# A change to a kernel

A Trainium2 kernel in Tile for eight cores. Each change is traced through the code before it is run; then its result is given, and at the end why.

## The inputs

From the reference program:

~~~python
D_MODEL = 2048
BATCH = 1
SEQ = 512
DEPTH = 1
SGU_WIDTH = D_MODEL
SGU_GROUPS = 8
SGU_GROUP_DIM = SGU_WIDTH // SGU_GROUPS
SGU_CHUNK = 128
GLA_HEADS = 4
GLA_KEY_WIDTH = D_MODEL // 2
GLA_VALUE_WIDTH = D_MODEL
GLA_HEAD_K = GLA_KEY_WIDTH // GLA_HEADS
GLA_HEAD_V = GLA_VALUE_WIDTH // GLA_HEADS
GLA_GATE_RANK = 16
GLA_GATE_TEMP = 16.0
GLA_CHUNK = 64
PEER_HEADS = 8
PEER_N_KEYS = 128
PEER_N_EXPERTS = PEER_N_KEYS * PEER_N_KEYS
PEER_QUERY_DIM = 256
PEER_HALF = PEER_QUERY_DIM // 2
PEER_TOPK = 16
PEER_TOKEN_BLOCK = 64
EPS = 1e-6
IN_SPLIT_SIZES = (SGU_WIDTH, SGU_WIDTH,
                  GLA_KEY_WIDTH, GLA_KEY_WIDTH,
                  GLA_VALUE_WIDTH, GLA_VALUE_WIDTH,
                  GLA_GATE_RANK,
                  D_MODEL, D_MODEL)
IN_WIDTH = sum(IN_SPLIT_SIZES)
kernel_name = "hybrid_sgu_gla_peer_block"
_drawn_inputs = setup_float32
def setup_float32(seed: int = 0) -> dict:
    key = jax.random.key(0)
    ks = jax.random.split(key, 20)
    f32 = jnp.float32
    L, D = DEPTH, D_MODEL
    def nrm(k, shape, scale):
        return jax.random.normal(k, shape, f32) * scale
    return {
        "x": jax.random.normal(ks[0], (BATCH, SEQ, D), f32),
        "g_mix": 1.0 + nrm(ks[1], (L, D), 0.02),
        "w_in": nrm(ks[2], (L, D, IN_WIDTH), D ** -0.5),
        "w_s": nrm(ks[3], (L, SGU_GROUPS, SGU_CHUNK, SGU_CHUNK), SGU_CHUNK ** -0.5),
        "b_s": 1.0 + nrm(ks[4], (L, SGU_GROUPS, SGU_CHUNK), 0.02),
        "ln_v_g": 1.0 + nrm(ks[5], (L, SGU_WIDTH), 0.02),
        "ln_v_b": nrm(ks[6], (L, SGU_WIDTH), 0.02),
        "w_alpha_up": nrm(ks[7], (L, GLA_GATE_RANK, GLA_KEY_WIDTH), GLA_GATE_RANK ** -0.5),
        "b_alpha": nrm(ks[8], (L, GLA_KEY_WIDTH), 0.02),
        "gla_norm_g": 1.0 + nrm(ks[9], (L, GLA_HEAD_V), 0.02),
        "w_branch_a": nrm(ks[10], (L, SGU_WIDTH, D), SGU_WIDTH ** -0.5),
        "w_branch_b": nrm(ks[11], (L, GLA_VALUE_WIDTH, D), GLA_VALUE_WIDTH ** -0.5),
        "w_out": nrm(ks[12], (L, D, D), D ** -0.5),
        "g_ffn": 1.0 + nrm(ks[13], (L, D), 0.02),
        "w_query": nrm(ks[14], (L, D, PEER_HEADS * PEER_QUERY_DIM), D ** -0.5),
        "sub_keys": nrm(ks[15], (L, PEER_HEADS, 2, PEER_N_KEYS, PEER_HALF), PEER_HALF ** -0.5),
        "expert_u": nrm(ks[16], (L, PEER_N_EXPERTS, D), D ** -0.5),
        "expert_v": nrm(ks[17], (L, PEER_N_EXPERTS, D), D ** -0.5),
        "g_final": 1.0 + nrm(ks[18], (D,), 0.02),
    }
def setup_float32(seed=0):
    import zlib
    import numpy as np
    out = dict(_drawn_inputs(seed))
    spreads = {}
    factors = {'g_mix': 3.481,
     'b_s': 8.0,
     'ln_v_g': 8.0,
     'ln_v_b': 8.0,
     'b_alpha': 8.0,
     'gla_norm_g': 8.0,
     'g_ffn': 8.0,
     'w_query': 6.018,
     'sub_keys': 6.024,
     'expert_u': 6.629,
     'expert_v': 5.993,
     'g_final': 2.841}
    for name, (base, spread) in spreads.items():
        noise = np.random.default_rng([zlib.crc32(name.encode()), seed]).standard_normal(out[name].shape)
        drawn = base * np.exp(spread * noise) if base else spread * noise
        out[name] = __import__('jax').numpy.asarray(drawn.astype(out[name].dtype))
    for name, factor in factors.items():
        out[name] = (out[name] * factor).astype(out[name].dtype)
    return out
def setup_inputs():
    return {k: jnp.asarray(v).astype(jnp.bfloat16) for k, v in setup_float32(0).items()}
~~~

## The kernel

This version passes the check below. Parts that the changes do not touch are left out, as marked.

~~~python
import random
from concourse import mybir
import concourse.bass as bass
from concourse.masks import make_identity
F32 = mybir.dt.float32
F16 = mybir.dt.float16
BF = mybir.dt.bfloat16
U32 = mybir.dt.uint32
ACT = mybir.ActivationFunctionType
ALU = mybir.AluOpType
AX = mybir.AxisListType
ALL = ("core_a", "core_b", "hbm")
GROUPS = [list(range(8))]
EPS = 1e-6
def input_shard_spec():
    return {
        "w_s": (None, ALL, None, None),
        "b_s": (None, ALL, None),
        "ln_v_g": (None, ALL),
        "ln_v_b": (None, ALL),
        "w_alpha_up": (None, None, ("core_a", "core_b")),
        "b_alpha": (None, ("core_a", "core_b")),
        "gla_norm_g": (None, "hbm"),
        "w_branch_a": (None, None, ALL),
        "w_branch_b": (None, None, ALL),
        "w_out": (None, None, ALL),
        "g_ffn": (None, ALL),
        "w_query": (None, None, ALL),
        "sub_keys": (None, ALL, None, None, None),
        "expert_u": (None, ALL, None),
        "expert_v": (None, ALL, None),
    }
PLAN = {
    "Lh": (0.375, 7.5, 7.6),
    "Ee": (2, 1, 1.5),
    "Ed": (4, 1, 1.5),
    "Ec": (2, 1, 1.5),
    "xt": (16, 0, 0),
    "xgT": (16, 0, 4),
    "junk": (4, 0, 0),
    "wqk": (8, 0, 1),
    "qkl": (2, 0, 1),
    "qkg": (16, 1, 1.4),
    "wal": (0.5, 0, 1),
    "wvav": (16, 0, 1.9),
    "wrau": (16, 1, 3),
    "wg": (16, 1, 4),
    "wab": (16, 2, 5),
    "wow": (8, 4.4, 6),
    "wq": (8, 6, 7),
    "xown": (2, 3, 6),
    "ut0": (16, 4.6, 8.0),
# ... lines 53 to 73 left out
    "Bc": (4, 1, 1.5),
    "qf": (2, 1, 2),
    "kf": (2, 1, 1.5),
    "Ea": (4, 1, 2),
    "Eb": (4, 1, 1.5),
    "qd64": (4, 1, 2),
    "kinv": (4, 1, 2),
    "q64h": (1, 1, 2),
    "q128": (2, 1, 2),
    "ke64": (1, 1, 2),
    "ke128": (2, 1, 2),
    "keT": (2, 1, 2),
    "v": (2, 1.9, 2),
    "attm": (1, 2, 2),
    "St": (2, 2, 2),
    "Sh": (2, 2, 2),
    "of": (4, 2, 3),
    "gv": (4, 1.9, 2),
    "vl": (4, 2, 2),
    "vln": (2, 2, 3),
    "gu": (4, 2, 3),
    "sr": (4, 2, 3),
    "og": (2, 2, 3),
    "sgu": (2, 2, 3),
    "ogT": (2, 2, 4),
    "sguT": (2, 2, 4),
    "gsc": (2, 4, 4),
    "gsc2": (2, 4, 4),
    "th": (4, 4, 5),
    "oTg": (16, 3, 5),
    "sgTg": (16, 3, 4.5),
    "m1": (4, 4.5, 5),
    "m2": (2, 5, 5),
    "mloc": (2, 5, 6),
    "mT": (16, 5, 6),
    "x2f": (4, 6, 7.5),
    "sq": (2, 6, 6.5),
    "x2g": (2, 6, 6.5),
    "x2t": (4, 7.4, 7.6),
    "x2r": (4, 7.5, 10),
    "x2gT": (16, 6, 7),
    "h2T": (16, 7, 8.9),
    "qT": (2, 7, 7),
    "sc": (4, 7, 7.4),
    "sc2": (4, 7, 7.4),
    "cand": (4, 7, 7.4),
    "cand2": (4, 7, 7.4),
    "eq": (4, 7, 7.4),
    "lsT": (6, 7.5, 7.55),
    "Ls": (0.75, 7.5, 8),
    "AB0": (2, 7.6, 8.5),
    "AB1": (2, 7.6, 8.5),
    "AB2": (2, 7.6, 8.5),
    "AB3": (2, 7.6, 8.5),
    "Gs": (16, 7.6, 8.5),
    "G": (16, 7.7, 8.9),
    "actg": (16, 7.1, 9),
    "V0": (16, 7.1, 9),
    "V1": (16, 8.2, 9),
    "V2": (16, 8.2, 9),
    "V3": (16, 8.4, 9),
    "pt0": (4, 9, 10),
    "pt1": (4, 9, 10),
    "rd0": (4, 9, 10),
    "rd1": (4, 9, 10),
    "fa0": (1, 9, 10),
    "fa1": (1, 9, 10),
    "fj": (1, 9, 10),
    "fo0": (1, 9, 10),
# ... lines 143 to 146 left out
def _place_in(order):
    off, placed = {}, []
    for n, (kb, a, b) in order:
        size = (int(kb * 1024) + 31) // 32 * 32
        for c in [0] + sorted(o + s for o, s, _, _ in placed):
            if all(c + size <= o or o + s <= c or b < a2 or b2 < a for o, s, a2, b2 in placed):
                off[n] = c
                placed.append((c, size, a, b))
                break
    return off, max(o + s for o, s, _, _ in placed)
def _place(plan):
    rng = random.Random(1)
    best = None
    for trial in range(150):
        w = 0.0 if trial == 0 else 1.0
        order = sorted(plan.items(), key=lambda t: (-t[1][0] * (1 + w * rng.random()), t[1][1]))
        got = _place_in(order)
        if best is None or got[1] < best[1]:
            best = got
    return best
def kernel(tc, ins, outs):
    nc = tc.nc
    off, total = _place(PLAN)
    with (
        tc.sbuf_pool(name="cst", bufs=1) as cp,
        tc.sbuf_pool(name="big", bufs=1) as bp,
        tc.psum_pool(name="mm", bufs=4) as pmm,
        tc.psum_pool(name="tr", bufs=2) as ptr,
        tc.psum_pool(name="ms", bufs=2) as pms,
    ):
        _body(tc, nc, ins, outs[0], off, cp, bp, pmm, ptr, pms)
def _pad(shape, dt):
    n = 512 if dt == F32 else 1024
    for d in shape[2:]:
        n //= d
    return [128, n] + list(shape[2:])
class _InOrder:
    def __init__(self, tc, engine):
        self._tc, self._engine, self._last = tc, engine, None
    def __getattr__(self, name):
        call = getattr(self._engine, name)
        def issue(*args, **kw):
            one = call(*args, **kw)
            if self._last is not None:
                self._tc.add_manual_dep(
                    one.ins, self._last, mybir.DependencyInfo(mybir.DependencyClass.NoSync, mybir.DependencyReason.DATA), reason="issue order"
                )
            self._last = one.ins.name
            return one
        return issue
def _body(tc, nc, ins, out, off, cp, bp, pmm, ptr, pms):
    V, S, T, Y = (_InOrder(tc, e) for e in (nc.vector, nc.scalar, nc.tensor, nc.sync))
    P = nc.gpsimd
    def big(name, shape, dt):
        return bp.tile(list(shape), dt, name=name, offset=off[name])
    def cst(name, shape, dt):
        return cp.tile(list(shape), dt, name=name)
    def mm_ps(shape=(128, 512)):
        return pmm.tile(list(shape), F32, name="mmp", padded_shape=_pad(shape, F32))
    def ms_ps(shape, dt=F32):
        return pms.tile(list(shape), dt, name="msp", padded_shape=_pad(shape, dt))
    def tr_ps(shape, dt):
        return ptr.tile(list(shape), dt, name="trp", padded_shape=_pad(shape, dt))
    def act(out_, in_, func, **kw):
        return S.activation(out=out_, in_=in_, func=func, **kw)
    def tt(eng, out_, a, b, op):
        return eng.tensor_tensor(out=out_, in0=a, in1=b, op=op)
    def stt(out_, a, s, b, op0, op1, **kw):
        return V.scalar_tensor_tensor(out=out_, in0=a, scalar=s, in1=b, op0=op0, op1=op1, **kw)
    def ts(eng, out_, a, s1, op0, s2=None, op1=None):
        if op1 is None:
            return eng.tensor_scalar(out=out_, in0=a, scalar1=s1, scalar2=None, op0=op0)
        return eng.tensor_scalar(out=out_, in0=a, scalar1=s1, scalar2=s2, op0=op0, op1=op1)
    def after(one, prev):
        tc.add_manual_dep(one.ins, prev.ins.name, mybir.DependencyInfo(mybir.DependencyClass.NoSync, mybir.DependencyReason.DATA), reason="issue order")
    def gather(dst, src, pat, sizes=None):
        with tc.collective(replica_groups=GROUPS, shared_outs=[dst], sems=1) as cc:
            (rv,) = cc.sems
            inc = cc.remote_dma_broadcast_einops(dst, src, remote_sem=rv, repeat=pat, sizes=sizes)
            cc.wait_inc(rv, inc, acquire=[dst])
    def alltoall(dst, src, pat, sizes=None):
        with tc.collective(replica_groups=GROUPS, shared_outs=[dst], sems=1) as cc:
            (rv,) = cc.sems
            inc = cc.remote_dma_broadcast_einops(dst, src, remote_sem=rv, rearrange=pat, sizes=sizes)
            cc.wait_inc(rv, inc, acquire=[dst])
    def behind(one, prev):
        tc.add_manual_dep(one.ins, prev.ins.name, mybir.DependencyInfo(mybir.DependencyClass.Sync, mybir.DependencyReason.DATA), reason="load order")
    pid = nc.partition_id()
    xt = big("xt", (128, 4, 2048), BF)
    xsrc = ins["x"][0].rearrange("(a p) d -> p a d", p=128)
    w_in = ins["w_in"][0].rearrange("(a p) n -> p a n", p=128)
    wqk = big("wqk", (128, 16, 256), BF)
    gmr = cst("gmr", (16, 128), BF)
    S.dma_start(out=gmr[:], in_=ins["g_mix"][0].rearrange("(a p) -> a p", p=128))
    wup = cst("wup", (16, 256), BF)
    S.dma_start(out=wup[:], in_=ins["w_alpha_up"][0])
    ba_b = cst("ba_b", (2, 128), BF)
    S.dma_start(out=ba_b[:], in_=ins["b_alpha"][0].rearrange("(a p) -> a p", p=128))
    def load_x(c):
        Y.dma_start(out=xt[:, :, c * 512:(c + 1) * 512], in_=xsrc[:, :, c * 512:(c + 1) * 512])
    def load_qk(c):
        ks = slice(c * 4, c * 4 + 4)
        Y.dma_start(out=wqk[:, ks, 0:128], in_=w_in[:, ks, bass.ds(4096 + pid * 128, 128)])
        Y.dma_start(out=wqk[:, ks, 128:256], in_=w_in[:, ks, bass.ds(5120 + pid * 128, 128)])
    for load, c in ((load_x, 0), (load_qk, 0), (load_x, 1), (load_qk, 1), (load_x, 2), (load_x, 3), (load_qk, 2), (load_qk, 3)):
        load(c)
    wal = big("wal", (128, 16, 16), BF)
    Y.dma_start(out=wal[:], in_=w_in[:, :, 10240:10256])
    wvav = big("wvav", (128, 16, 512), BF)
    for c in range(2):
        ks = slice(c * 8, c * 8 + 8)
        Y.dma_start(out=wvav[:, ks, 0:256], in_=w_in[:, ks, bass.ds(6144 + pid * 256, 256)])
        Y.dma_start(out=wvav[:, ks, 256:512], in_=w_in[:, ks, bass.ds(2048 + pid * 256, 256)])
    idb = cst("idb", (128, 128), BF)
    make_identity(nc, idb[:])
    idh = cst("idh", (128, 128), F16)
    V.tensor_copy(idh[:], idb[:])
    idf = cst("idf", (128, 128), F32)
    V.tensor_copy(idf[:], idb[:])
    id2 = cst("id2", (128, 128), BF)
    ts(V, id2[:], idb[:], 2.0, ALU.mult)
    onesf = cst("onesf", (128, 128), F32)
    V.memset(onesf[:], 1.0)
    onesb = cst("onesb", (128, 1), BF)
    V.memset(onesb[:], 1.0)
    onesh = cst("onesh", (128, 128), F16)
# ... lines 273 to 277 left out
    iota = cst("iota", (128, 128), F16)
    P.iota(iota[:], pattern=[[1, 128]], base=0, channel_multiplier=0, allow_small_or_imprecise_dtypes=True)
    iot16 = cst("iot16", (128, 16), F16)
    P.iota(iot16[:], pattern=[[1, 16]], base=0, channel_multiplier=0, allow_small_or_imprecise_dtypes=True)
    msk = cst("msk", (128, 128), F32)
    P.affine_select(out=msk[:], in_=onesf[:], pattern=[[1, 128]], compare_op=ALU.is_ge, fill=0.0, base=0, channel_multiplier=-1)
# ... lines 284 to 294 left out
    V.tensor_copy(gmix[:], gmp[:])
    xgT = big("xgT", (128, 16, 512), F16)
    qkp = [mm_ps() for _ in range(2)]
    def rows_up(c):
        tp = tr_ps((128, 2, 512), BF)
        for j in range(2):
            k = 2 * c + j
            for i in range(4):
                T.transpose(tp[:, j, i * 128:(i + 1) * 128], xt[:, i, k * 128:(k + 1) * 128], idb[:])
        for j in range(2):
            k = 2 * c + j
            ts(V, xgT[:, k], tp[:, j], gmix[:, k:k + 1], ALU.mult)
    def qk_up(c):
        for k in range(2 * c, 2 * c + 2):
            for n in range(2):
                T.matmul(qkp[n][:], lhsT=wqk[:, k, n * 128:(n + 1) * 128], rhs=xgT[:, k], start=(k == 0), stop=(k == 15))
    rows_up(0)
    rows_up(1)
    for c in range(4):
        qk_up(c)
        rows_up(c + 2)
    rows_up(6)
    rows_up(7)
    for c in range(4, 8):
        qk_up(c)
    junk = big("junk", (128, 512), BF)
    ssp4 = cst("ssp4", (128, 4, 4), F32)
    for c in range(4):
        for i in range(4):
            act(junk[:], xt[:, i, c * 512:(c + 1) * 512], ACT.Square, accum_out=ssp4[:, i, c:c + 1])
    ssx = cst("ssx", (128, 4), F32)
    V.tensor_reduce(out=ssx[:], in_=ssp4[:], axis=AX.X, op=ALU.add)
    rsx = cst("rsx", (128, 4), F32)
    ts(V, ssx[:], ssx[:], 1.0 / 2048, ALU.mult, EPS, ALU.add)
    tt(P, rsx[:], ssx[:], negh[:], ALU.pow)
    hrsx = cst("hrsx", (128, 4), F32)
    ts(V, hrsx[:], rsx[:], 0.5, ALU.mult)
    rbc = cst("rbc", (128, 512), F32)
    bap = ms_ps((128, 2), BF)
    T.transpose(bap[:], ba_b[:], idb[0:2, 0:2])
    ba = cst("ba", (128, 2), F32)
    V.tensor_copy(ba[:], bap[:])
    qkl = big("qkl", (128, 2, 512), F16)
    qkg = big("qkg", (128, 8, 2, 512), F16)
    alp = ms_ps((16, 64))
    mine = bass.ds(nc.tensor.partition_id() * 64, 64)
    for k in range(16):
        T.matmul(alp[:], lhsT=wal[:, k], rhs=xgT[:, k, mine], start=(k == 0), stop=(k == 15))
    all_ = cst("all_", (16, 64), F32)
    ts(V, qkl[:, 0], qkp[0][:], 1.0 / 64, ALU.mult)
    act(qkl[:, 1], qkp[1][:], ACT.Copy, scale=1.0 / 64)
    V.tensor_copy(all_[:], alp[:])
    alg = cst("alg", (16, 8, 64), F32)
    with tc.collective(replica_groups=GROUPS, shared_outs=[alg[:], qkg[:]], sems=2) as cc:
        inc0 = cc.remote_dma_broadcast_einops(alg[:], all_[:], remote_sem=cc.sems[0], repeat="R p f -> S p R f")
        inc1 = cc.remote_dma_broadcast_einops(qkg[:], qkl[:], remote_sem=cc.sems[1], repeat="R p a f -> S p R a f")
        cc.wait_inc(cc.sems[0], inc0, acquire=[alg[:]])
        cc.wait_inc(cc.sems[1], inc1, acquire=[qkg[:]])
    lam = big("lam", (128, 2, 512), F32)
    lamn = big("lamn", (128, 2, 512), F32)
    Bc = big("Bc", (128, 8, 128), F32)
    pvv = []
    got = []
    alT = cst("alT", (16, 512), F16)
    def row_scales():
        ps = ms_ps((128, 512))
        for i in range(4):
            dg = cst(f"dga{i}", (128, 128), F32)
            ts(V, dg[:], idf[:], rsx[:, i:i + 1], ALU.mult)
            T.matmul(ps[:, i * 128:(i + 1) * 128], lhsT=onesf[:], rhs=dg[:], start=True, stop=True)
        V.tensor_copy(rbc[:], ps[:])
        got.append(tt(V, alT[:], alg[:].rearrange("p r f -> p (r f)"), rbc[0:16], ALU.mult))
    def v_tile(i):
        ps = mm_ps()
        for k in range(16):
            T.matmul(ps[:], lhsT=xgT[:, k, i * 128:(i + 1) * 128], rhs=wvav[:, k], start=(k == 0), stop=(k == 15))
            if i == 0 and k == 2:
                row_scales()
            if i == 0 and k in (10, 12):
                log_gate((k - 10) // 2)
        return ps
    def log_gate(d):
        zp = ms_ps((128, 512))
        T.matmul(zp[:], lhsT=wup[:, d * 128:(d + 1) * 128], rhs=alT[:], start=True, stop=True)
        act(lam[:, d], zp[:], ACT.Abs, bias=ba[:, d:d + 1])
        ts(V, lamn[:, d], zp[:], ba[:, d:d + 1], ALU.add, 0.0, ALU.min)
    pvv.append(v_tile(0))
    act(lam[:], lam[:], ACT.Exp, scale=-1.0)
    act(lam[:], lam[:], ACT.Ln, bias=1.0)
    pv = nc.vector.partition_id()
    pair = bass.ds((pv // 2) * 2, 2)
    qf = big("qf", (128, 8, 128), F16)
    kf = big("kf", (128, 8, 128), F16)
    rb2 = rbc[:].unsqueeze(1).to_broadcast([128, 2, 512])
    for d in range(2):
        tt(V, lamn[:, d], lamn[:, d], lam[:, d], ALU.subtract)
        V.tensor_tensor_scan(out=Bc[:, 4 * d:4 * d + 4].rearrange("p a b -> p (a b)"),
                             data0=rmask[:].rearrange("p a b -> p (a b)"), data1=lamn[:, d],
                             initial=0.0, op0=ALU.mult, op1=ALU.add)
    SC = 1.0 / 16
    Ea = big("Ea", (128, 8, 128), F32)
    Eb = big("Eb", (128, 8, 128), F32)
    Ec = big("Ec", (128, 8, 64), F32)
# ... lines 398 to 406 left out
    tt(V, Ee[:], Bc[:, :, 64:128], Bc[:, :, 63:64].to_broadcast([128, 8, 64]), ALU.subtract)
    act(Ea[:], Bc[:], ACT.Exp, scale=SC)
    act(Eb[:, :, 0:64], Bc[:, :, 0:64], ACT.Exp, scale=-SC)
    act(Eb[:, :, 64:128], Ee[:], ACT.Exp, scale=-SC)
    stt(qf[:].rearrange("p (d i) t -> p d (i t)", d=2), qkg[:, pair, 0], 4.0, rb2, ALU.mult, ALU.mult)
    stt(kf[:].rearrange("p (d i) t -> p d (i t)", d=2), qkg[:, pair, 1], 64.0, rb2, ALU.mult, ALU.mult)
    tt(P, Ec[:], Bc[:, :, 63:64].to_broadcast([128, 8, 64]), Bc[:, :, 0:64], ALU.subtract)
    tt(P, Ed[:], Bc[:, :, 127:128].to_broadcast([128, 8, 128]), Bc[:], ALU.subtract)
    act(Ee[:], Ee[:], ACT.Exp, scale=SC)
    act(Ec[:], Ec[:], ACT.Exp, scale=SC)
    act(Ed[:], Ed[:], ACT.Exp, scale=SC)
    tt(V, kinv[:], kf[:], Eb[:], ALU.mult)
    tt(V, qd64[:, :, 0:64], qf[:, :, 0:64], Ea[:, :, 0:64], ALU.mult)
# ... lines 420 to 423 left out
    wrau = big("wrau", (128, 16, 512), BF)
    behind(Y.dma_start(out=wrau[:, :, 0:256], in_=w_in[:, :, bass.ds(8192 + pid * 256, 256)]), got[0])
    behind(Y.dma_start(out=wrau[:, :, 256:512], in_=w_in[:, :, bass.ds(pid * 256, 256)]), got[0])
    gng = cst("gng", (128, 256), BF)
    Y.dma_start(out=gng[:], in_=ins["gla_norm_g"][0:1, :].partition_broadcast(128))
    lng = cst("lng", (128, 256), BF)
    Y.dma_start(out=lng[:], in_=ins["ln_v_g"][0:1, :].partition_broadcast(128))
    lnb = cst("lnb", (128, 256), BF)
    Y.dma_start(out=lnb[:], in_=ins["ln_v_b"][0:1, :].partition_broadcast(128))
    wsr = cst("wsr", (128, 128), BF)
    Y.dma_start(out=wsr[:], in_=ins["w_s"][0, 0])
    bsr = cst("bsr", (1, 128), BF)
    Y.dma_start(out=bsr[:], in_=ins["b_s"][0])
    wg = big("wg", (128, 16, 512), BF)
    behind(Y.dma_start(out=wg[:, :, 0:256], in_=w_in[:, :, bass.ds(10256 + pid * 256, 256)]), got[0])
    behind(Y.dma_start(out=wg[:, :, 256:512], in_=w_in[:, :, bass.ds(12304 + pid * 256, 256)]), got[0])
    vv = big("v", (128, 4, 256), F16)
    gv = big("gv", (128, 4, 256), F32)
    bst = cst("bst", (128, 4, 6), F32)
    mv = cst("mv", (128, 4, 2), F32)
    for i in range(4):
        ps = pvv[0] if i == 0 else v_tile(i)
        act(vv[:, i], ps[:, 0:256], ACT.Copy, scale=rsx[:, i:i + 1])
        act(gv[:, i], ps[:, 256:512], ACT.Gelu, scale=rsx[:, i:i + 1])
        if i == 1:
            act(q64h[:], qd64[:, :, 64:128], ACT.Copy)
        V.bn_stats(out=bst[:, i], in_=gv[:, i])
        V.bn_aggr(out=mv[:, i], in_=bst[:, i])
    bsp = ms_ps((128, 2), BF)
    T.transpose(bsp[:, 0:1], bsr[:], idb[0:1, 0:1])
    bs = cst("bs", (128, 1), F32)
    V.tensor_copy(bs[:], bsp[:, 0:1])
    wsp = ms_ps((128, 128), BF)
    T.transpose(wsp[:], wsr[:], idb[:])
    wsc = cst("wsc", (128, 128), BF)
    V.tensor_copy(wsc[:], wsp[:])
# ... lines 460 to 464 left out
    def stage_u(j0, j1, prev=None):
        for j in range(j0, j1):
            us[j] = big(f"us{j}", (128, 2048), BF)
            ld = Y.dma_start(out=us[j][:], in_=usrc[j * 128:(j + 1) * 128, :])
            if prev is not None:
                behind(ld, prev)
    def turn_u(j0, j1):
        for e in range(j0, j1):
# ... lines 473 to 475 left out
            for hf in range(2):
                if hf == 0:
                    tp = pmm.tile([128, 8, 128], BF, name="mmp", padded_shape=_pad((128, 8, 128), BF))
                else:
                    tp = tr_ps((128, 8, 128), BF)
                for d in range(8):
                    dd = hf * 8 + d
                    T.transpose(tp[:, d], us[e][:, dd * 128:(dd + 1) * 128], idb[:])
                dst = ut[q][:, hf * 8:hf * 8 + 8, j * 128:(j + 1) * 128]
                if hf == 0:
# ... lines 486 to 501 left out
    vln = big("vln", (128, 4, 256), F16)
    def norm_a():
        got = V.tensor_reduce(out=lsr[:].rearrange("p a b -> p (a b)"), in_=lsg[:].rearrange("p r f -> p f r"), axis=AX.X, op=ALU.add)
        behind(Y.dma_start(out=wab[:, 0], in_=ins["w_branch_a"][0].rearrange("(a p) n -> p a n", p=128)), got)
        behind(Y.dma_start(out=wab[:, 1], in_=ins["w_branch_b"][0].rearrange("(a p) n -> p a n", p=128)), got)
        stage_u(0, 6, got)
        ts(V, lsr[:], lsr[:], 0.125, ALU.mult)
        V.tensor_copy(lmu[:], lsr[:, :, 0])
        tt(V, lvr[:], lmu[:], lmu[:], ALU.mult)
        tt(V, lvr[:], lsr[:, :, 1], lvr[:], ALU.subtract)
        ts(V, lvr[:], lvr[:], EPS, ALU.add)
        tt(P, lrs[:], lvr[:], negh[:], ALU.pow)
    def norm_b():
        stt(lms[:], lmu[:], -1.0, lrs[:], ALU.mult, ALU.mult)
        for i in range(4):
            act(vl[:, i], gv[:, i], ACT.Identity, scale=lrs[:, i:i + 1], bias=lms[:, i:i + 1])
    def norm_c(i):
        tt(V, vl[:, i:i + 2], vl[:, i:i + 2], lng[:].unsqueeze(1).to_broadcast([128, 2, 256]), ALU.mult)
        tt(V, vln[:, i:i + 2], vl[:, i:i + 2], lnb[:].unsqueeze(1).to_broadcast([128, 2, 256]), ALU.add)
    keT = big("keT", (128, 4, 256), F16)
    of = big("of", (128, 4, 256), F32)
# ... lines 523 to 527 left out
    def gla_keys(i):
        tp = tr_ps((128, 256), F16)
        for d in range(2):
            T.transpose(tp[:, d * 128:(d + 1) * 128], ke128[:, 4 * d + i], idh[:])
        act(keT[:, i], tp[:], ACT.Copy)
    def gla_att(i):
        ap_ = ms_ps((128, 256))
        for d in range(2):
            T.matmul(ap_[:, 0:128], lhsT=kinv[:, 4 * d + i], rhs=qd64[:, 4 * d + i], start=(d == 0), stop=(d == 1))
        for d in range(2):
            T.matmul(ap_[0:64, 128:192], lhsT=ke64[:, 4 * d + i], rhs=q64h[:, 4 * d + i], start=(d == 0), stop=(d == 1))
        tt(V, attm[:, i], ap_[:, 0:128], msk[:], ALU.mult)
        V.tensor_copy(attm[0:64, i, 64:128], ap_[0:64, 128:192])
    def gla_state(i):
        sp_ = ms_ps((128, 512))
        for d in range(2):
            T.matmul(sp_[:, d * 256:(d + 1) * 256], lhsT=keT[:, i, d * 128:(d + 1) * 128], rhs=vv[:, i], start=True, stop=True)
        for d in range(2):
            if i == 0:
                V.tensor_copy(St[:, d], sp_[:, d * 256:(d + 1) * 256])
            else:
                stt(St[:, d], St[:, d], dec[:, 4 * d + i], sp_[:, d * 256:(d + 1) * 256], ALU.mult, ALU.add)
        V.tensor_copy(Sh[:, i % 2], St[:])
    def gla_out(i):
        op_ = ms_ps((128, 256))
        T.matmul(op_[:], lhsT=attm[:, i], rhs=vv[:, i], start=True, stop=(i == 0))
        if i > 0:
            for d in range(2):
                T.matmul(op_[:], lhsT=q128[:, 4 * d + i], rhs=Sh[:, (i - 1) % 2, d], start=False, stop=(d == 1))
        act(of[:, i], op_[:], ACT.Copy)
        act(jnk2[:], op_[:], ACT.Square, accum_out=oss[:, i:i + 1])
    tt(V, q128[:], qf[:], Ea[:], ALU.mult)
    steps = [(gla_keys, 0), (gla_keys, 1), (gla_keys, 2), (gla_att, 0), (gla_state, 0), (gla_att, 1), (gla_out, 0), (gla_att, 2),
             (gla_state, 1), (gla_out, 1), (gla_att, 3), (gla_state, 2), (gla_out, 2), (gla_out, 3)]
    def out_stats():
        osr = cst("osr", (128, 4), F32)
        osp = osg[:, pair, :]
        V.tensor_copy(osr[:].unsqueeze(1), osp[:, 0:1])
        tt(V, osr[:].unsqueeze(1), osr[:].unsqueeze(1), osp[:, 1:2], ALU.add)
        ts(V, osr[:], osr[:], 1.0 / 512, ALU.mult, EPS, ALU.add)
        ors = cst("ors", (128, 4), F32)
        tt(P, ors[:], osr[:], negh[:], ALU.pow)
        tt(V, ors[:], ors[:], hrsx[:], ALU.mult)
        return ors
    gu = big("gu", (128, 4, 256), F32)
    sr = big("sr", (128, 4, 256), F32)
    sgu = big("sgu", (128, 4, 256), F16)
    sgT = big("sguT", (128, 2, 512), F16)
    og = big("og", (128, 4, 256), F16)
    ogT = big("ogT", (128, 2, 512), F16)
    def spatial(i):
        ps = ms_ps((128, 256))
        T.matmul(ps[:], lhsT=wsT[:], rhs=vln[:, i], start=True, stop=True)
        stt(sgu[:, i], ps[:], bs[:, 0:1], gu[:, i], ALU.add, ALU.mult)
    def turn(src, dst):
        for c in range(2):
            tp = tr_ps((128, 512), F16)
            for i in range(4):
                T.transpose(tp[:, i * 128:(i + 1) * 128], src[:, i, c * 128:(c + 1) * 128], idh[:])
            V.tensor_copy(dst[:, c], tp[:])
    between = {(1, 3): norm_a, (1, 11): norm_b, (2, 3): lambda: norm_c(0), (3, 2): lambda: norm_c(2),
               (3, 0): lambda: spatial(0), (3, 6): lambda: spatial(1), (3, 12): lambda: spatial(2)}
    for i in range(4):
        ps = mm_ps()
        for k in range(16):
            T.matmul(ps[:], lhsT=xgT[:, k, i * 128:(i + 1) * 128], rhs=wrau[:, k], start=(k == 0), stop=(k == 15))
            if (i, k) in between:
                between[i, k]()
            if k % 4 == 1 and steps and i * 16 + k > 0:
                do, j = steps.pop(0)
                do(j)
                if (do, j) == (gla_out, 3):
                    osg = cst("osg", (128, 8, 4), F32)
                    gather(osg[:], oss[:], "R p f -> S p R f")
        act(gu[:, i], ps[:, 256:512], ACT.Gelu, scale=rsx[:, i:i + 1])
        act(sr[:, i], ps[:, 0:256], ACT.Tanh, scale=hrsx[:, i:i + 1])
        stt(sr[:, i], sr[:, i], 1.0, ps[:, 0:256], ALU.add, ALU.mult)
        tt(V, sr[:, i], sr[:, i], gng[:], ALU.mult)
    sgTg = big("sgTg", (128, 8, 2, 512), F16)
    xown = big("xown", (128, 4, 256), BF)
    Y.dma_start(out=xown[:], in_=xsrc[:, :, bass.ds(pid * 256, 256)])
    th = big("th", (128, 4, 512), F16)
    oTg = big("oTg", (128, 8, 2, 512), F16)
    for n in range(4):
        ps = mm_ps()
        for k in range(16):
            T.matmul(ps[:], lhsT=wg[:, k, n * 128:(n + 1) * 128], rhs=xgT[:, k], start=(k == 0), stop=(k == 15))
            if (n, k) == (0, 3):
                spatial(3)
# ... lines 617 to 622 left out
            if (n, k) == (1, 9):
                turn(og, ogT)
                gather(oTg[:], ogT[:], "R p a f -> S p R a f")
        gsc = big("gsc" if n % 2 == 0 else "gsc2", (128, 512), F32)
        tt(V, gsc[:], ps[:], rbc[:], ALU.mult)
        act(th[:, n], gsc[:], ACT.Tanh, scale=0.5)
    m_loc = big("mloc", (128, 2, 512), F16)
    mT = big("mT", (128, 2, 8, 512), F16)
    m1 = big("m1", (128, 2, 512), F32)
    wow = big("wow", (128, 16, 256), BF)
    for n in range(2):
        ps = mm_ps()
        for k in range(16):
            one = T.matmul(ps[:], lhsT=wab[:, 0, k, n * 128:(n + 1) * 128], rhs=sgTg[:, k // 2, k % 2], start=(k == 0), stop=(k == 15))
            if n == 0 and k == 0:
                stage_u(6, 12, one)
                behind(Y.dma_start(out=wow[:], in_=ins["w_out"][0].rearrange("(a p) n -> p a n", p=128)), one)
        stt(m1[:, n], th[:, n], 1.0, ps[:], ALU.add, ALU.mult)
    turn_u(0, 3)
    for n in range(2):
        ps = mm_ps()
        for k in range(16):
            one = T.matmul(ps[:], lhsT=wab[:, 1, k, n * 128:(n + 1) * 128], rhs=oTg[:, k // 2, k % 2], start=(k == 0), stop=(k == 15))
            if n == 0 and k == 0:
                stage_u(12, 16, one)
        m2 = big("m2", (128, 512), F32)
        stt(m2[:], th[:, 2 + n], 1.0, ps[:], ALU.add, ALU.mult)
        tt(V, m_loc[:, n], m1[:, n], m2[:], ALU.add)
        gather(mT[:, n], m_loc[:, n], "R p f -> S p R f")
    turn_u(3, 9)
    g2r = cst("g2r", (2, 128), BF)
    Y.dma_start(out=g2r[:], in_=ins["g_ffn"][0].rearrange("(a p) -> a p", p=128))
    g2p = ms_ps((128, 2), BF)
    T.transpose(g2p[:], g2r[:], idb[0:2, 0:2])
    g2h = cst("g2h", (128, 2), F32)
    ts(V, g2h[:], g2p[:], 0.5, ALU.mult)
    x2f = big("x2f", (128, 2, 512), F32)
    x2g = big("x2g", (128, 2, 512), F16)
    sq = big("sq", (128, 2, 512), BF)
    x2gT = big("x2gT", (128, 2, 8, 512), F16)
    wq = big("wq", (128, 16, 256), BF)
    xps = [mm_ps() for _ in range(2)]
    for n in range(2):
        for i in range(4):
            T.matmul(xps[n][:, i * 128:(i + 1) * 128], lhsT=xown[:, i, n * 128:(n + 1) * 128], rhs=id2[:], start=(i == 0), stop=False,
                     skip_group_check=True)
    for a in range(2):
        for n in range(2):
            for r in range(8):
                one = T.matmul(xps[n][:], lhsT=wow[:, 2 * r + a, n * 128:(n + 1) * 128], rhs=mT[:, a, r], start=False, stop=(a == 1 and r == 7),
                         skip_group_check=True)
            if (a, n) == (0, 0):
                behind(Y.dma_start(out=wq[:], in_=ins["w_query"][0].rearrange("(a p) n -> p a n", p=128)), one)
# ... lines 676 to 678 left out
    for n in range(2):
        act(sq[:, n], xps[n][:], ACT.Square, scale=0.5)
    for n in range(2):
        act(x2f[:, n], xps[n][:], ACT.Copy, scale=0.5)
    turn_u(9, 12)
    ssp = ms_ps((128, 4))
# ... lines 685 to 726 left out
    actg = big("actg", (128, 16, 512), F16)
    def act_u(e, between=None):
        ps = mm_ps()
        for k in range(16):
            T.matmul(ps[:], lhsT=ut[e // 4][:, k, (e % 4) * 128:(e % 4 + 1) * 128], rhs=h2T[:, k % 2, k // 2],
                     start=(k == 0), stop=(k == 15))
            if between is not None and k == 3:
                between()
        act(actg[:, e], ps[:], ACT.Gelu)
    def scores():
        pss = [ms_ps((128, 512)) for _ in range(2)]
        for i in range(4):
            for n in range(2):
                c = (i % 2) * 256 + n * 128
                T.matmul(pss[i // 2][:, c:c + 128], lhsT=qT[:, n, i * 128:(i + 1) * 128], rhs=skT[:, n], start=True, stop=True)
        for i in range(4):
            act(sc[:, i].rearrange("p a b -> p (a b)"), pss[i // 2][:, (i % 2) * 256:(i % 2) * 256 + 256], ACT.Copy, scale=rs64[:, i:i + 1])
        turn_u(15, 16)
# ... lines 745 to 753 left out
    NEG = -3.0e38
    def best16(chains):
        for v, p, r, w in chains:
            V.max(v[:, 0:8], r)
        for v, p, r, w in chains:
            V.max_index(p[:, 0:8], v[:, 0:8], r)
        for v, p, r, w in chains:
            V.match_replace(w, v[:, 0:8], r, NEG)
        for v, p, r, w in chains:
            V.max(v[:, 8:16], w)
        for v, p, r, w in chains:
            V.max_index(p[:, 8:16], v[:, 8:16], w)
# ... lines 766 to 790 left out
    Gs = big("Gs", (128, 4, 8, 16, 16), F16)
    G = big("G", (128, 4, 8, 16, 16), F16)
    vs = []
    vsrc = ins["expert_v"][0].rearrange("(a p) d -> p a d", p=128)
    def load_v(q, prev=None):
        v = big(f"V{q}", (128, 4, 2048), BF)
        ld = Y.dma_start(out=v[:], in_=vsrc[:, 4 * q:4 * q + 4])
        if prev is not None:
            behind(ld, prev)
        vs.append(v)
    def rows_out(i0):
        for i in range(i0, i0 + 2):
            tp = tr_ps((128, 256), F32)
            for n in range(2):
                T.transpose(tp[:, n * 128:(n + 1) * 128], x2f[:, n, i * 128:(i + 1) * 128], idf[:])
            act(x2t[:, i], tp[:], ACT.Copy)
    def send_rows():
        x2r = big("x2r", (128, 4, 256), F32)
        alltoall(x2r[:], x2t[:], "R (S t) i c -> S (R t) i c")
        return x2r
    def softmax():
        bs_ = cst("bsub", (128, 4, 16), F32)
        tt(V, bs_[:], bv[:], bv[:, :, 0:1].to_broadcast([128, 4, 16]), ALU.subtract)
        act(bs_[:], bs_[:], ACT.Exp)
        bz = cst("bz", (128, 4), F32)
        V.tensor_reduce(out=bz[:], in_=bs_[:], axis=AX.X, op=ALU.add)
        V.reciprocal(bz[:], bz[:])
        tt(V, lists[:, 2], bs_[:], bz[:].unsqueeze(2).to_broadcast([128, 4, 16]), ALU.mult)
    def send_lists():
        for n in range(3):
            lp = ms_ps((16, 512), F16) if n < 2 else tr_ps((16, 512), F16)
            for i in range(4):
                T.transpose(lp[:, i * 128:(i + 1) * 128], lists[:, n, i], idh[:])
            V.tensor_copy(lsT[:, n].rearrange("k (s i u) -> k s i u", s=8, i=4), lp[:].rearrange("k (i s u) -> k s i u", i=4, s=8))
        alltoall(Lh[:], lsT[:], "R k c (S t) -> S (R k) c t")
        V.tensor_copy(Ls[:], Lh[:])
    def weigh(g):
        ab = big(f"AB{g % 4}", (128, 2, 4, 128), F16)
        gp = ms_ps((128, 4, 128))
        for j in range(4):
            t = g * 4 + j
            ts(P if j == 0 else V, ab[:, 0, j], iota[:], Ls[:, 0, t:t + 1], ALU.is_equal, Ls[:, 2, t:t + 1], ALU.mult)
            seen.append(ts(V, ab[:, 1, j], iota[:], Ls[:, 1, t:t + 1], ALU.is_equal))
            T.matmul(gp[:, j], lhsT=ab[:, 1, j], rhs=ab[:, 0, j], start=True, stop=True)
        i, t0 = g // 4, (g % 4) * 4
        act(Gs[:, i, :, :, t0:t0 + 4].rearrange("p s i t -> p t (s i)"), gp[:], ACT.Copy)
        if g % 4 == 3:
            alltoall(G[:, i].rearrange("p r i t -> p r (i t)"), Gs[:, i].rearrange("p s i t -> p s (i t)"), "R p S x -> S p R x")
    def gate(i):
        for e in range(0, 16, 4):
            for f in range(e, e + 4):
                a3 = actg[:, f, i * 128:(i + 1) * 128].rearrange("p (r u) -> p r u", u=16)
                tt(V, a3, a3, G[:, i, :, f], ALU.mult)
    seen = []
    groups = {e: (2 * e - 16, 2 * e - 14) for e in range(8, 16)}
    for e in range(16):
        if e > 0:
            act_u(e, send_lists if e == 7 else None)
        if e == 0:
            load_v(0, got2)
        if e == 1:
            x2t = big("x2t", (128, 4, 256), F32)
            rows_out(0)
        if e == 2:
            rows_out(2)
            x2r = send_rows()
        if e == 5:
            softmax()
        for g in range(*groups.get(e, (0, 0))):
            weigh(g)
        if e in (8, 9, 11):
            load_v({8: 1, 9: 2, 11: 3}[e], seen[0])
    gf8 = cst("gf8", (128, 256), BF)
    for n in range(8):
# ... lines 865 to 869 left out
    def total(i):
        rd = rds[i]
        if i < 3:
            fa = big(f"fa{i % 2}", (128, 256), F32)
            V.tensor_reduce(out=fa[:], in_=rd[:].rearrange("p r c -> p c r"), axis=AX.X, op=ALU.add)
            tt(V, fa[:], fa[:], x2r[:, i], ALU.add)
        else:
            fa = last
            add_last(6, 8)
        fj = big("fj", (128, 256), F32)
        fss = cst(f"fss{i}", (128, 1), F32)
        act(fj[:], fa[:], ACT.Square, accum_out=fss[:])
        return fa, fss
    def add_last(n0, n1):
        for n in range(n0, n1):
            T.matmul(last[:], lhsT=pick[:, (7 - n) * 16:(7 - n) * 16 + 128], rhs=rds[3][:, n], start=False, stop=(n == 7))
    def finish(i, fa, fss):
        fsp = ms_ps((128, 1))
        T.matmul(fsp[:], lhsT=bones[:], rhs=fss[:], start=True, stop=True)
        frs = cst(f"frs{i}", (128, 1), F32)
        act(frs[:], fsp[:], ACT.Sqrt, scale=1.0 / 2048, bias=epsc[:])
        V.reciprocal(frs[:], frs[:])
        fo = big(f"fo{i % 2}", (128, 256), BF)
        stt(fo[:], fa[:], frs[:], gf8[:], ALU.mult, ALU.mult)
        fg = big(f"fg{i % 2}", (128, 2048), BF)
        gather(fg[:], fo[:], "R (n t) c -> S (R t) (n c)", sizes=dict(n=8))
        Y.dma_start(out=out[0, i * 128:(i + 1) * 128, :], in_=fg[:])
    gate(0)
    for i in range(4):
        pt = big(f"pt{i % 2}", (128, 2048), F16)
        rds[i] = big(f"rd{i % 2}", (128, 8, 256), F16)
        for n in range(4):
            ps = mm_ps()
            for e in range(16):
                T.matmul(ps[:], lhsT=actg[:, e, i * 128:(i + 1) * 128], rhs=vs[e // 4][:, e % 4, n * 512:(n + 1) * 512],
                   start=(e == 0), stop=(e == 15))
            if i == 3 and n == 3:
                act(pt[:, 1536:1792], ps[:, 0:256], ACT.Copy)
                V.tensor_copy(pt[:, 1792:2048], ps[:, 256:512])
            elif n % 2 == 0:
                act(pt[:, n * 512:(n + 1) * 512], ps[:], ACT.Copy)
            else:
                V.tensor_copy(pt[:, n * 512:(n + 1) * 512], ps[:])
            if i < 3 and n == 3:
                alltoall(rds[i][:], pt[:], "R (S t) (n c) -> S (n t) R c", sizes=dict(n=8))
            if i < 3 and n == 0:
                gate(i + 1)
            if i > 0 and n == (1 if i < 3 else 0):
                part = total(i - 1)
            if i > 0 and n == (3 if i < 3 else 1):
                finish(i - 1, *part)
            if i == 3 and n > 1:
                c0, c1 = (0, 6) if n == 2 else (6, 8)
                alltoall(rds[i][:, c0:c1].rearrange("p n c -> p (n c)"), pt[:, c0 * 256:c1 * 256], "R (S t) c -> S (R t) c")
            if i == 3 and n == 2:
                last = ms_ps((128, 256))
                T.matmul(last[:], lhsT=idf[:], rhs=x2r[:, 3], start=True, stop=False)
    add_last(0, 6)
    finish(3, *total(3))
~~~

## The check

Each version is built for the chip and then run in the instruction-level simulator with its race detector on. The run must end, and the outputs must be finite and agree with the reference within bounds. A version can fail by a data race, a semaphore race, a deadlock, NaN or inf, wrong values, a read of memory that it has not written, or a refusal by the build. The simulator fills memory that was never written with NaN and refuses most reads of bytes that still belong to an earlier tile. Tile gives a tile its slot at its first write; tiles of one tag take their slots in the order in which the code first writes them, while other ready work may be reordered; a deadlock over slots is found when the kernel is built.

## Change 1, to the kernel above

~~~diff
--- before.py
+++ after.py
@@ -31,13 +31,14 @@
         "expert_v": (None, ALL, None),
     }
 PLAN = {
+    "junk2": (1, 0, 0),
     "Lh": (0.375, 7.5, 7.6),
     "Ee": (2, 1, 1.5),
     "Ed": (4, 1, 1.5),
     "Ec": (2, 1, 1.5),
     "xt": (16, 0, 0),
     "xgT": (16, 0, 4),
-    "junk": (4, 0, 0),
+    "junk": (2, 0, 0),
     "wqk": (8, 0, 1),
     "qkl": (2, 0, 1),
     "qkg": (16, 1, 1.4),
@@ -83,12 +84,12 @@
     "ke64": (1, 1, 2),
     "ke128": (2, 1, 2),
     "keT": (2, 1, 2),
-    "v": (2, 1.9, 2),
+    "v": (2, 1, 2),
     "attm": (1, 2, 2),
     "St": (2, 2, 2),
     "Sh": (2, 2, 2),
     "of": (4, 2, 3),
-    "gv": (4, 1.9, 2),
+    "gv": (4, 1, 2),
     "vl": (4, 2, 2),
     "vln": (2, 2, 3),
     "gu": (4, 2, 3),
@@ -106,11 +107,11 @@
     "m2": (2, 5, 5),
     "mloc": (2, 5, 6),
     "mT": (16, 5, 6),
-    "x2f": (4, 6, 7.5),
+    "x2f": (2, 6, 7.5),
     "sq": (2, 6, 6.5),
     "x2g": (2, 6, 6.5),
-    "x2t": (4, 7.4, 7.6),
-    "x2r": (4, 7.5, 10),
+    "x2t": (2, 7.4, 7.6),
+    "x2r": (2, 7.5, 10),
     "x2gT": (16, 6, 7),
     "h2T": (16, 7, 8.9),
     "qT": (2, 7, 7),
@@ -126,8 +127,8 @@
     "AB2": (2, 7.6, 8.5),
     "AB3": (2, 7.6, 8.5),
     "Gs": (16, 7.6, 8.5),
-    "G": (16, 7.7, 8.9),
-    "actg": (16, 7.1, 9),
+    "G": (16, 7.7, 10),
+    "actg": (16, 7.1, 10),
     "V0": (16, 7.1, 9),
     "V1": (16, 8.2, 9),
     "V2": (16, 8.2, 9),
@@ -232,6 +233,8 @@
     def behind(one, prev):
         tc.add_manual_dep(one.ins, prev.ins.name, mybir.DependencyInfo(mybir.DependencyClass.Sync, mybir.DependencyReason.DATA), reason="load order")
     pid = nc.partition_id()
+    pair = bass.ds((pid // 2) * 2, 2)
+    mine = bass.ds(pid * 64, 64)
     xt = big("xt", (128, 4, 2048), BF)
     xsrc = ins["x"][0].rearrange("(a p) d -> p a d", p=128)
     w_in = ins["w_in"][0].rearrange("(a p) n -> p a n", p=128)
@@ -253,10 +256,15 @@
     wal = big("wal", (128, 16, 16), BF)
     Y.dma_start(out=wal[:], in_=w_in[:, :, 10240:10256])
     wvav = big("wvav", (128, 16, 512), BF)
-    for c in range(2):
-        ks = slice(c * 8, c * 8 + 8)
+    for c in range(4):
+        ks = slice(c * 4, c * 4 + 4)
         Y.dma_start(out=wvav[:, ks, 0:256], in_=w_in[:, ks, bass.ds(6144 + pid * 256, 256)])
         Y.dma_start(out=wvav[:, ks, 256:512], in_=w_in[:, ks, bass.ds(2048 + pid * 256, 256)])
+    wake = big("junk", (128, 1024), BF)
+    V.memset(wake[:], 0.0)
+    wps = mm_ps()
+    for n in range(7):
+        T.matmul(wps[:], lhsT=wake[:, 0:128], rhs=wake[:, 512:1024], start=True, stop=True)
     idb = cst("idb", (128, 128), BF)
     make_identity(nc, idb[:])
     idh = cst("idh", (128, 128), F16)
@@ -317,7 +325,7 @@
     rows_up(7)
     for c in range(4, 8):
         qk_up(c)
-    junk = big("junk", (128, 512), BF)
+    junk = big("junk2", (128, 512), BF)
     ssp4 = cst("ssp4", (128, 4, 4), F32)
     for c in range(4):
         for i in range(4):
@@ -337,7 +345,6 @@
     qkl = big("qkl", (128, 2, 512), F16)
     qkg = big("qkg", (128, 8, 2, 512), F16)
     alp = ms_ps((16, 64))
-    mine = bass.ds(nc.tensor.partition_id() * 64, 64)
     for k in range(16):
         T.matmul(alp[:], lhsT=wal[:, k], rhs=xgT[:, k, mine], start=(k == 0), stop=(k == 15))
     all_ = cst("all_", (16, 64), F32)
@@ -364,25 +371,32 @@
             T.matmul(ps[:, i * 128:(i + 1) * 128], lhsT=onesf[:], rhs=dg[:], start=True, stop=True)
         V.tensor_copy(rbc[:], ps[:])
         got.append(tt(V, alT[:], alg[:].rearrange("p r f -> p (r f)"), rbc[0:16], ALU.mult))
-    def v_tile(i):
-        ps = mm_ps()
-        for k in range(16):
-            T.matmul(ps[:], lhsT=xgT[:, k, i * 128:(i + 1) * 128], rhs=wvav[:, k], start=(k == 0), stop=(k == 15))
-            if i == 0 and k == 2:
-                row_scales()
-            if i == 0 and k in (10, 12):
-                log_gate((k - 10) // 2)
-        return ps
+    def v_tiles(i0, i1):
+        pss = [mm_ps() for _ in range(i0, i1)]
+        for c in range(0, 16, 4):
+            for i in range(i0, i1):
+                for k in range(c, c + 4):
+                    T.matmul(pss[i - i0][:], lhsT=xgT[:, k, i * 128:(i + 1) * 128], rhs=wvav[:, k], start=(k == 0), stop=(k == 15))
+                    if i0 == 0 and (i, k) == (0, 2):
+                        row_scales()
+                    if i0 == 0 and (i, k) in ((1, 5), (0, 9)):
+                        log_gate((k - 5) // 4)
+        return pss
     def log_gate(d):
         zp = ms_ps((128, 512))
         T.matmul(zp[:], lhsT=wup[:, d * 128:(d + 1) * 128], rhs=alT[:], start=True, stop=True)
         act(lam[:, d], zp[:], ACT.Abs, bias=ba[:, d:d + 1])
         ts(V, lamn[:, d], zp[:], ba[:, d:d + 1], ALU.add, 0.0, ALU.min)
-    pvv.append(v_tile(0))
+    vv = big("v", (128, 4, 256), F16)
+    gv = big("gv", (128, 4, 256), F32)
+    bst = cst("bst", (128, 4, 6), F32)
+    mv = cst("mv", (128, 4, 2), F32)
+    pvv += v_tiles(0, 2)
     act(lam[:], lam[:], ACT.Exp, scale=-1.0)
     act(lam[:], lam[:], ACT.Ln, bias=1.0)
-    pv = nc.vector.partition_id()
-    pair = bass.ds((pv // 2) * 2, 2)
+    for i in range(2):
+        act(vv[:, i], pvv[i][:, 0:256], ACT.Copy, scale=rsx[:, i:i + 1])
+        act(gv[:, i], pvv[i][:, 256:512], ACT.Copy, scale=rsx[:, i:i + 1])
     qf = big("qf", (128, 8, 128), F16)
     kf = big("kf", (128, 8, 128), F16)
     rb2 = rbc[:].unsqueeze(1).to_broadcast([128, 2, 512])
@@ -437,14 +451,15 @@
     wg = big("wg", (128, 16, 512), BF)
     behind(Y.dma_start(out=wg[:, :, 0:256], in_=w_in[:, :, bass.ds(10256 + pid * 256, 256)]), got[0])
     behind(Y.dma_start(out=wg[:, :, 256:512], in_=w_in[:, :, bass.ds(12304 + pid * 256, 256)]), got[0])
-    vv = big("v", (128, 4, 256), F16)
-    gv = big("gv", (128, 4, 256), F32)
-    bst = cst("bst", (128, 4, 6), F32)
-    mv = cst("mv", (128, 4, 2), F32)
     for i in range(4):
-        ps = pvv[0] if i == 0 else v_tile(i)
-        act(vv[:, i], ps[:, 0:256], ACT.Copy, scale=rsx[:, i:i + 1])
-        act(gv[:, i], ps[:, 256:512], ACT.Gelu, scale=rsx[:, i:i + 1])
+        if i == 2:
+            pvv += v_tiles(2, 4)
+        ps = pvv[i]
+        if i < 2:
+            act(gv[:, i], gv[:, i], ACT.Gelu)
+        else:
+            act(vv[:, i], ps[:, 0:256], ACT.Copy, scale=rsx[:, i:i + 1])
+            act(gv[:, i], ps[:, 256:512], ACT.Gelu, scale=rsx[:, i:i + 1])
         if i == 1:
             act(q64h[:], qd64[:, :, 64:128], ACT.Copy)
         V.bn_stats(out=bst[:, i], in_=gv[:, i])
@@ -585,7 +600,7 @@
             for i in range(4):
                 T.transpose(tp[:, i * 128:(i + 1) * 128], src[:, i, c * 128:(c + 1) * 128], idh[:])
             V.tensor_copy(dst[:, c], tp[:])
-    between = {(1, 3): norm_a, (1, 11): norm_b, (2, 3): lambda: norm_c(0), (3, 2): lambda: norm_c(2),
+    between = {(1, 7): norm_a, (1, 15): norm_b, (2, 7): lambda: norm_c(0), (3, 2): lambda: norm_c(2),
                (3, 0): lambda: spatial(0), (3, 6): lambda: spatial(1), (3, 12): lambda: spatial(2)}
     for i in range(4):
         ps = mm_ps()
@@ -593,7 +608,7 @@
             T.matmul(ps[:], lhsT=xgT[:, k, i * 128:(i + 1) * 128], rhs=wrau[:, k], start=(k == 0), stop=(k == 15))
             if (i, k) in between:
                 between[i, k]()
-            if k % 4 == 1 and steps and i * 16 + k > 0:
+            if k % 4 == 1 and steps and i * 16 + k > 8:
                 do, j = steps.pop(0)
                 do(j)
                 if (do, j) == (gla_out, 3):
@@ -656,7 +671,7 @@
     T.transpose(g2p[:], g2r[:], idb[0:2, 0:2])
     g2h = cst("g2h", (128, 2), F32)
     ts(V, g2h[:], g2p[:], 0.5, ALU.mult)
-    x2f = big("x2f", (128, 2, 512), F32)
+    x2f = big("x2f", (128, 2, 512), F16)
     x2g = big("x2g", (128, 2, 512), F16)
     sq = big("sq", (128, 2, 512), BF)
     x2gT = big("x2gT", (128, 2, 8, 512), F16)
@@ -800,12 +815,12 @@
         vs.append(v)
     def rows_out(i0):
         for i in range(i0, i0 + 2):
-            tp = tr_ps((128, 256), F32)
+            tp = tr_ps((128, 256), F16)
             for n in range(2):
-                T.transpose(tp[:, n * 128:(n + 1) * 128], x2f[:, n, i * 128:(i + 1) * 128], idf[:])
+                T.transpose(tp[:, n * 128:(n + 1) * 128], x2f[:, n, i * 128:(i + 1) * 128], idh[:])
             act(x2t[:, i], tp[:], ACT.Copy)
     def send_rows():
-        x2r = big("x2r", (128, 4, 256), F32)
+        x2r = big("x2r", (128, 4, 256), F16)
         alltoall(x2r[:], x2t[:], "R (S t) i c -> S (R t) i c")
         return x2r
     def softmax():
@@ -849,7 +864,7 @@
         if e == 0:
             load_v(0, got2)
         if e == 1:
-            x2t = big("x2t", (128, 4, 256), F32)
+            x2t = big("x2t", (128, 4, 256), F16)
             rows_out(0)
         if e == 2:
             rows_out(2)
@@ -923,6 +938,6 @@
                 alltoall(rds[i][:, c0:c1].rearrange("p n c -> p (n c)"), pt[:, c0 * 256:c1 * 256], "R (S t) c -> S (R t) c")
             if i == 3 and n == 2:
                 last = ms_ps((128, 256))
-                T.matmul(last[:], lhsT=idf[:], rhs=x2r[:, 3], start=True, stop=False)
+                T.matmul(last[:], lhsT=idh[:], rhs=x2r[:, 3], start=True, stop=False)
     add_last(0, 6)
     finish(3, *total(3))
~~~

### Trace

1. The diff, hunk by hunk.
 - `PLAN`: `junk2` (1 KB) is new and `junk` goes from 4 to 2 KB. `v` and `gv` start at phase 1. `x2f`, `x2t` and `x2r` are halved. `G` and `actg` last to phase 10.
 - `pair` and `mine` are now built from `pid`.
 - `wvav` loads in four chunks.
 - `wake` plus seven matmuls into `wps` (pool `mm`) are new.
 - The squares use `junk2`.
 - `v_tile` becomes `v_tiles`, two PSUM tiles interleaved. `vv` and `gv` are declared earlier, and rows 0 and 1 are evacuated early.
 - The Gelu of rows 0 and 1 runs in place.
 - `between` keys and the `steps` threshold move.
 - `x2f`, `x2t`, `x2r` and the `rows_out` PSUM tile become F16, with `idh` as identity, also in the `last` matmul.

2. Sizes. `wake` is 1024 bf16 values, 2048 bytes, against `junk` 2 KB. The new `junk` tile is 512 bf16, 1024 bytes, against `junk2` 1 KB. `x2f` is 2·512·2 = 2048 bytes, `x2t` and `x2r` are 4·256·2 = 2048 bytes; each entry says 2. `v` is 4·256·2 = 2048 and `gv` 4·256·4 = 4096, as planned. All fit exactly.

3. Do longer lifetimes exhaust space? `_place_in` separates plans whose phases touch, because only `b < a2` or `b2 < a` frees an overlap. `v` and `gv` add 6 KB at phase 1. `G` and `actg` now lie beside `pt`, `rd`, `fa` and `fo` at 9 to 10, but the named entries there (four V at 64, 32 for G and actg, 16 for pt and rd, a few KB more) stay far under the roughly 208 KiB usable per partition that the Trainium skill gives. The whole total cannot be formed from the printed plan.

4. `G` to phase 10: `gate(i + 1)` reads `G` and writes `actg` while `pt0` is already written at i=0. With the old ends, `pt` had only to avoid `actg` at phase 9; now `G` is also kept apart. The longer plan matches the loop.

5. `wake`: is it written before it is read? `V.memset(wake[:], 0.0)` covers all 1024 columns; the matmuls read `wake[:, 0:128]` and `wake[:, 512:1024]`, both bf16 in SBUF. Output is 512 fp32, one bank. Each matmul has `start=True, stop=True`, so each opens and closes its own group. Nobody reads `wps`, so its slot frees after the seventh matmul.

6. Slots of `mm`, four of them: wps 0, qkp 1 and 2, pvv[0] 3, pvv[1] 0, pvv[2] 1, pvv[3] 2. pvv[1] waits only for the seven matmuls. pvv[2] and pvv[3] wait for the `qkl` reads, emitted before `v_tiles(0, 2)`. The next tile, in the wrau loop, takes slot 3, whose readers are the early `vv` and `gv` copies. Every wait points to earlier code, and the `_InOrder` chains also follow code order, so no cycle forms.

7. `v_tiles(0, 2)` by hand. c=0: i=0 k=0..3 with `row_scales()` after k=2; i=1 k=0..3. c=4: i=0 k=4..7; i=1 k=4, 5, then `log_gate((5 - 5) // 4)` = 0. c=8: i=0 k=8, 9, then `log_gate(1)`. c=12 ends with k=15 on both, `stop` set. Do the open groups spoil one another's bits? The Trainium skill says a clearing matmul touches only its own 2 KiB bank, and pss[0] and pss[1] are separate full banks; `row_scales` and `log_gate` write `ms` tiles. The sums stay whole.

8. Is `alT` there for `log_gate(0)`? `row_scales` writes it in its last line, at k=2, before (1,5) in code. `lam` receives both halves before `act(lam[:], lam[:], ACT.Exp, scale=-1.0)`. The order remains.

9. `wvav` chunks: ks 0-4, 4-8, 8-12, 12-16, two column halves each. All 16 by 512 are covered before any matmul consumes them, Tile supplying the waits.

10. Rows 0 and 1: `act(gv[:, i], pvv[i][:, 256:512], ACT.Copy, scale=rsx...)` and then `act(gv[:, i], gv[:, i], ACT.Gelu)`. Gelu(scale·x) is the same value as one pass, since `gv` is F32. The in-place read and write name identical elements, both on ScalarE. `V.bn_stats` follows the Gelu. Rows 2 and 3 take the single pass after `pvv += v_tiles(2, 4)`; the list then has four entries.

11. `pid` on new engines: `mine` feeds a TensorE `rhs` and `pair` feeds VectorE operands, where engine-specific ids stood. Can a general id serve there? It comes from `nc.partition_id()`, not from one named engine, and it is not rewritten in the printed lines. The arithmetic is unchanged: pid·64 spans 0 to 448 in 512, and pid 7 gives pair 6..7 of 8. How the builder lowers this on each engine is not printed. The values agree, and a small doubt about lowering stays.

12. `steps`: the condition `k % 4 == 1` with `i * 16 + k > 8` gives k=9, 13 at i=0 and four each for i=1, 2, 3: 2 + 12 = 14. The list has 8 + 6 = 14. The last, `(gla_out, 3)`, falls at (3, 13), so `osg` is created and gathered inside the loop. No step is dropped.

13. Order of the norm calls: norm_a (1,7), norm_b (1,15), norm_c(0) (2,7), spatial(0) (3,0), norm_c(2) (3,2), spatial(1) (3,6), spatial(2) (3,12), spatial(3) in the next loop. `vln` rows 0 and 1 exist before spatial(0) and spatial(1), rows 2 and 3 before spatial(2). `gu[:, 2]` is written when i=2 ends. `norm_a` delays its loads through `behind`, yet its wait is on an earlier vector instruction. `ms` tiles are read in code order too.

14. F16 residual. `T.transpose(tp[:, ...], x2f[...], idh[:])` has F16 input, identity and PSUM tile, as the transpose writes the input dtype. The skill's pairing warning concerns odd counts and steps; here each is 128 contiguous F16 elements from an even start. ScalarE then reads PSUM, allowed for any dtype. `x2t` and `x2r` agree in dtype for `alltoall`. In `last`, `lhsT=idh` and `rhs=x2r[:, 3]` are both F16, accumulating in fp32 with the F16 `rds`. `tt(V, fa[:], fa[:], x2r[:, i], ALU.add)` converts on load.

15. Does F16 cost accuracy? The residual is x plus a mixed branch, moderate in size, and F16 keeps 11 bits against the 8 of the BF output. Other uses of `x2f` may lie in lines 685 to 726, which are left out; nothing printed needs F32 there.

16. Weighing: steps 2 to 15 yield no fault. The riskiest new access is the `pid`-derived slice on TensorE and VectorE, closed in value by `bass.ds(pid * 64, 64)` and `bass.ds((pid // 2) * 2, 2)`; next is the interleaved PSUM pair, closed by separate banks. The forecast is that the version passes, with residual doubt over the left-out lines and the id lowering.

Verdict before the run: it passes the check (chance of passing: 82 in 100).

### Result

The version passed the check.

## Why change 1 passed

A near version deadlocked:

~~~text
concourse.bass_interp.DeadlockException: Deadlock detected!
Tile rd1_2418 (needed by I-2513, InstRemoteDMABroadcastHostgenTriggerAnt from kernel.py::229) is waiting for a slot of tag 'offset=69632 bytes=4096 bufs=1 align_bytes=32' of pool 'big' (bufs=1); live tiles on the bytes of that tag's free slots: G_1708.
Tile fa0_2471 (needed by I-2472, InstTensorReduce from kernel.py::190) is waiting for a slot of tag 'offset=73728 bytes=1024 bufs=1 align_bytes=32' of pool 'big' (bufs=1); live tiles on the bytes of that tag's free slots: G_1708.
If tiles on the same bytes must be live at the same time, give one of them other bytes, for example with offset= or a larger ring window.
[cut]
~~~

From that version to this one:

~~~diff
--- before.py
+++ after.py
@@ -128,6 +128,6 @@
     "AB3": (2, 7.6, 8.5),
     "Gs": (16, 7.6, 8.5),
-    "G": (16, 7.7, 8.9),
-    "actg": (16, 7.1, 9),
+    "G": (16, 7.7, 10),
+    "actg": (16, 7.1, 10),
     "V0": (16, 7.1, 9),
     "V1": (16, 8.2, 9),
@@ -234,7 +234,6 @@
         tc.add_manual_dep(one.ins, prev.ins.name, mybir.DependencyInfo(mybir.DependencyClass.Sync, mybir.DependencyReason.DATA), reason="load order")
     pid = nc.partition_id()
-    pv = nc.vector.partition_id()
-    pair = bass.ds((pv // 2) * 2, 2)
-    mine = bass.ds(nc.tensor.partition_id() * 64, 64)
+    pair = bass.ds((pid // 2) * 2, 2)
+    mine = bass.ds(pid * 64, 64)
     xt = big("xt", (128, 4, 2048), BF)
     xsrc = ins["x"][0].rearrange("(a p) d -> p a d", p=128)
~~~

The easiest place to break is the byte plan for `G`. Its last reader is `gate(3)`, called at i=2, n=0 in the final loop. Before that come `fa0`, first written in `total(0)` at i=1, n=1, and `rd1`, the target of the `alltoall` at i=1, n=3. Both entries start at phase 9.

The near version had `"G": (16, 7.7, 8.9)`. In `_place_in`, `b2 < a` reads 8.9 < 9, so `G` could share their bytes. Its message shows this: `fa0_2471` and `rd1_2418` each wait while `G_1708` is live. `fa0` is needed by I-2472, a VectorE reduce; `G` is freed only after `gate(3)`, whose VectorE multiplies `_InOrder` puts behind that reduce. That is a cycle.

Here `"G": (16, 7.7, 10)` makes the test 10 < 9, so the bytes stay apart. The rule comes from the code and the message: a tile's phases must cover its last reader when a tile that could share its bytes is first written after it and that reader is ordered behind this write. `actg` ended at 9, which already failed 9 < 9.

The starting kernel also has 8.9 and passes. Likely its sizes gave `_place` offsets without this overlap; they are not printed. The `pid` lines also differ, but the printed part of the message does not involve them.

On a chip. No chip run of this version is shown, and a pass in the simulator leaves that open.

The trace in hindsight. The forecast was right. Step 4 decided it: it saw `gate(i + 1)` reading `G` beside phase-9 tiles, and that the new end keeps them apart. It did not follow `fa0` into the cycle, and step 16 ranked the `pid` slices as riskiest instead.

Step 4 is false where it says "`pt` had only to avoid `actg` at phase 9": `V0` to `V3` also end at 9, and `x2r`, `rd0`, `rd1`, `fa0` and `fa1` span phase 9 too.

The counts hold on recount: 2 + 12 = 14 steps, 64, 32 and 16 KB in step 3, and the slots of step 6. The pass settles the doubts on `pid` lowering and F16 accuracy for this check. Steps 13 and 15 rested partly on left-out lines.

To carry over. When a byte plan lets tiles share bytes by phase and the change resizes entries, check that each tile's end phase covers its last reader in the code, not the phase that sounds right. A second tile, first written after the first one but earlier on the same in-order engine than that last reader, deadlocks if it shares those bytes.
